# A change to a kernel

A Trainium2 kernel in Tile. Each change is traced through the code before it is run; then its result is given, and at the end why.

## The inputs

From the reference program:

~~~python
D_MODEL = 1024
BATCH = 1
SEQ = 256
DEPTH = 2
D_FF = 2816
EPS = 1e-6
FOURIER_GROUPS = 8
FOURIER_GROUP_DIM = 128
FOURIER_WIDTH = FOURIER_GROUPS * FOURIER_GROUP_DIM
DIL_PAIRS = ((128, 1), (512, 4), (2048, 16))
DIL_HEADS_PER_GROUP = 2
DIL_HEAD_DIM = 64
DIL_HEADS = DIL_HEADS_PER_GROUP * len(DIL_PAIRS)
DIL_WIDTH = DIL_HEADS * DIL_HEAD_DIM
DIL_OUT_WIDTH = DIL_HEADS_PER_GROUP * DIL_HEAD_DIM
DIFF_HEADS = 4
DIFF_HEAD_DIM = 64
DIFF_QK_WIDTH = DIFF_HEADS * 2 * DIFF_HEAD_DIM
DIFF_V_DIM = 2 * DIFF_HEAD_DIM
DIFF_V_WIDTH = DIFF_HEADS * DIFF_V_DIM
SUBLN_EPS = 1e-5
Q_BLOCK = 128
IN_WIDTH = FOURIER_WIDTH + 3 * DIL_WIDTH + 2 * DIFF_QK_WIDTH + DIFF_V_WIDTH
N_BRANCHES = 3
NUM_BUCKETS = 32
MAX_DISTANCE = 1024
N_BIAS_HEADS = DIL_HEADS + DIFF_HEADS
NEG_INF = -1e30
DEPTH_2 = 1
MOBA_HEADS = 8
MOBA_HEAD_DIM = 128
MOBA_WIDTH = MOBA_HEADS * MOBA_HEAD_DIM
MOBA_BLOCK = 256
MOBA_TOPK = 3
MOBA_QCHUNK = 32
ROPE_DIM = MOBA_HEAD_DIM // 4
ROPE_THETA = 500000.0
def setup_inputs(seed=0):
    out = dict(first_inputs(seed))
    for name, value in second_inputs(seed + 1).items():
        if name != "x":
            out[name + "_2"] = value
    return out
def setup_inputs(seed=0):
    import zlib
    import numpy as np
    out = dict(_drawn_inputs(seed))
    spreads = {}
    factors = {}
    for name, (base, spread) in spreads.items():
        noise = np.random.default_rng([zlib.crc32(name.encode()), seed]).standard_normal(out[name].shape)
        drawn = base * np.exp(spread * noise) if base else spread * noise
        out[name] = jnp.asarray(drawn.astype(out[name].dtype))
    for name, factor in factors.items():
        out[name] = (out[name] * factor).astype(out[name].dtype)
    return out
~~~

## The kernel

This version passes the check below. Parts that the changes do not touch are left out, as marked.

~~~python
import math
import numpy as np
import concourse.bacc as bacc
import concourse.bass as bass
import concourse.tile as tile
from concourse import mybir
from concourse.bass_utils import run_bass_kernel_spmd
FT = mybir.dt.float32
FR = mybir.dt.float32r
BF = mybir.dt.bfloat16
I32 = mybir.dt.int32
AF = mybir.ActivationFunctionType
OP = mybir.AluOpType
AX = mybir.AxisListType
PSUM = bass.MemoryType.PSUM
S, D, L = 256, 1024, 2
DFF = 2816
# ... lines 18 to 24 stand in the diff
def first_interleaved(w, blocks):
    return [ks(w, 4 * h, 4 * h + 4, a, b) for h in range(2) for a, b in blocks]
# ... lines 27 to 36 left out
    tiles = [(d, k, 512 * n, 512 * n + 512) for n in range(2) for k in range(22)]
# ... lines 38 to 69 left out
def dense_chunks():
    out = []
    for l in range(L):
        out += ffn_chunks(*(("w_ffn1_" + s, l) for s in ("gate", "up", "down")))
        out += mixer_chunks(l)
        out += ffn_chunks(*(("w_ffn2_" + s, l) for s in ("gate", "up", "down")))
    return out + second_chunks()
def width(chunk):
    return sum(c1 - c0 for _, _, c0, c1 in chunk)
def constants():
# ... lines 80 to 111 left out
    for i, h in enumerate(GLA_LEVELS):
        mid = t // (2 * h) * 2 * h + h
        ex[i] = np.where(t >= mid, (s >= mid) & (s <= t), (s > t) & (s < mid))
        mk[:, i] = (s // (2 * h) == t // (2 * h)) & (s % (2 * h) < h) & (t % (2 * h) >= h)
    ex[7], ex[8] = s > t, s <= t
# ... lines 117 to 123 stand in the diff
def cols(v):
    v = np.asarray(v)
    return np.ascontiguousarray(np.moveaxis(v.reshape(*v.shape[:-1], -1, 128), -1, 0))
def layout(a):
    o = {}
    parts = []
    for ch in dense_chunks():
        rows = [a[w][l][128 * k:128 * k + 128, c0:c1] for (w, l), k, c0, c1 in ch]
        parts.append(np.concatenate(rows, 1).ravel())
# ... lines 133 to 145 stand in the diff
    o["head"] = np.concatenate([np.eye(128, dtype=np.float32), gains.reshape(128, 48)], 1)
    o["g_final"] = np.ascontiguousarray(a["g_final"])
# ... lines 148 to 164 left out
def build(tc, I, out):
    nc = tc.nc
    I = {k[2:]: v for k, v in I.items()}
    V, A, T, G, SP = nc.vector, nc.scalar, nc.tensor, nc.gpsimd, nc.sync
    def pool(name, bufs, **kw):
        return tc.tile_pool(name=name, bufs=bufs, reuse_waits="tile", **kw)
    def bcast_row(ap, n, off=0):
        return bass.AP(tensor=ap.tensor, offset=ap.offset + off, ap=[[0, 128], [1, n]])
    def rep(ap, n, axis):
        dims = [list(d) for d in ap.ap]
        dims.insert(axis, [0, n])
        return bass.AP(tensor=ap.tensor, offset=ap.offset, ap=dims)
    opened = {}
    def enter(name, bufs, **kw):
        p = pool(name, bufs, **kw)
        opened[name] = p
        return p.__enter__()
# ... lines 182 to 187 left out
    ident, gains = head[:, :128], head[:, 128:].rearrange("p (a b) -> p a b", a=6)
# ... lines 189 to 199 left out
    tables = tc.dram_tile([128, 5120], FT, name="tables")
    poswgt = tc.dram_tile([2, 128, 2, NE], FT, name="poswgt")
# ... lines 202 to 219 stand in the diff
                    if parts == 2 and i == 0:
# ... lines 221 to 273 stand in the diff
        if scale is None:
            A.activation(hi, src, AF.Copy)
            V.tensor_tensor(lo, src, hi, OP.subtract)
        else:
            A.activation(hi, src, AF.Copy, scale=scale)
            V.scalar_tensor_tensor(lo, src, scale, hi, op0=OP.mult, op1=OP.subtract)
    def prod(ps, xh, xl, wh, wl, start, stop_):
        T.matmul(ps, lhsT=xh, rhs=wh, start=start, stop=False)
        T.matmul(ps, lhsT=xh, rhs=wl, start=False, stop=False)
        T.matmul(ps, lhsT=xl, rhs=wh, start=False, stop=stop_)
    def mm_tok(ps, X, klist, w, last, mid=None):
        n = len(klist) // 2
        for h in range(2):
            wh, wl = get()
# ... lines 288 to 294 left out
    def wide(p, X, lo=0, hi=8):
        wh, wl = get()
# ... lines 297 to 299 left out
    def rms_power(o, ss, scale, eps):
        V.tensor_scalar(o, ss, scale, eps, op0=OP.mult, op1=OP.add)
        n = o.shape[-1]
        G.tensor_tensor(o, o, mhalf[:, :n], op=OP.pow)
    dense = []
    off = 0
    for ch in dense_chunks():
# ... lines 307 to 320 stand in the diff
    stp = enter("stat", 5)
    xtp = [enter("xt", 1)]
    adp = enter("ada", 2)
    ad1 = enter("ada1", 1)
    psA = enter("psA", 6, space=PSUM)
    psT = enter("psT", 2, space=PSUM)
# ... lines 327 to 335 left out
    def side_steps():
        oh = ad1.tile([32, 512], FT, name="tb_oh", tag="acc")
# ... lines 338 to 351 left out
        G.dma_start(tables, bass.AP(tensor=table.tensor, offset=table.offset, ap=[[0, 128], [1, 5120]]))
        A.activation(c, c, AF.Silu)
        yield
        tiles = {}
        def load(i):
            if i < 96:
                s, k = divmod(i, 8)
                tiles[i] = adp.tile([128, 512], FT, name="ada_w")
                G.dma_start(tiles[i], I["ada"][s // 2, k][:, 512 * (s % 2):512 * (s % 2) + 512])
        load(0)
        load(1)
        for _ in range(3):
# ... lines 364 to 390 left out
        return (xtp[0].tile([128, 8, S], FR, name="xth"), xtp[0].tile([128, 8, S], FR, name="xtl"))
    def turned(src, k, n=2):
# ... lines 393 to 398 left out
    def make_xt(X, src, half, gcol=None, after=None):
# ... lines 400 to 437 left out
    def ffn(norm, following):
        X = norm.X
        with pool("ffn", 1) as fp, pool("ffw", 2) as fw:
# ... lines 441 to 446 left out
            for j in range(6):
# ... lines 448 to 453 left out
                def step(ps, lo, n):
                    mm_tok(ps, X, range(lo, lo + n), w, 7)
# ... lines 456 to 484 left out
            for c in range(22):
# ... lines 486 to 488 left out
                wh, wl = get()
# ... lines 490 to 504 left out
    class Steps:
        def __init__(self, units):
            self.todo, self.live = list(units), []
        def step(self):
            if self.todo:
                self.live.append(self.todo.pop(0))
            for u in list(self.live):
                if next(u, "end") == "end":
                    self.live.remove(u)
            return bool(self.todo or self.live)
# ... lines 515 to 521 stand in the diff
        mp = enter("mx", 1)
        qk = mp.tile([128, 14, S], FT, name="qk")
        bias_t = mp.tile([128, 4096], FT, name="bias", tag="bm")
        bias = bias_t[:, :3840].rearrange("p (a b) -> p a b", a=10)
        G.dma_start(bias, bass.AP(tensor=tables.tensor, offset=tables.offset + 127,
                                  ap=[[5119, 128], [512, 10], [1, 384]]))
        yaT = (mp.tile([128, 8, S], FR, name="yah"), mp.tile([128, 8, S], FR, name="yal"))
        rb = mp.tile([128, S], FT, name="rbc")
        lv = mp.tile([128, 4, 64], FT, name="lam_v")
        G.dma_start(lv, bass.AP(tensor=I["lam"].tensor, offset=I["lam"].offset + 256 * l,
                                ap=[[0, 128], [64, 4], [1, 64]]))
        sg = mp.tile([128, 1], FT, name="subln")
# ... lines 534 to 554 left out
        ps = [[bank("a") for _ in range(2)] for _ in range(2)]
# ... lines 556 to 624 left out
        def dil_unit(s, qt):
# ... lines 626 to 649 left out
            po = bank("dpv")
# ... lines 651 to 656 left out
        def diff_unit(h, qt):
# ... lines 658 to 660 left out
            for m in range(2):
                rows = slice(64 * m, 64 * m + 64)
                T.matmul(p[m][:, :256], lhsT=qk[rows, 6 + h, q], rhs=qk[rows, 10 + h], start=True, stop=True)
            lo = aw.tile([128, 2, 256], FT, name="flog", tag="lo")
# ... lines 665 to 684 left out
            if h == 0:
                yct[qt].append(vp.tile([128, 4, 128], FT, name="fon"))
            rc, ss, on = yct[qt]
            po = bank("fpv")
# ... lines 689 to 701 left out
            for i in range(4):
                T.transpose(pt[:, 128 * i:128 * i + 128], on[:, i], ident)
            split(ycT[0][:, :, q], ycT[1][:, :, q], pt.rearrange("p (a b) -> p a b", a=4), sg)
        def fin_b():
# ... lines 706 to 708 left out
            p = turned(ybn, 0, 1)
# ... lines 710 to 716 stand in the diff
                mm_tok(ps, X, chunk4(h), w, 7)
            for t in range(2):
                A.activation(v[:, t], ps[t][:, :w], AF.Copy, scale=norm.r[:, t:t + 1])
        def gate(j, dst):
            bg = zb.tile([128, 512], FT, name="bg")
            G.dma_start(bg, bcast_row(I["b_gate"], 512, 3072 * l + 512 * j))
            ps = [bank("z") for _ in range(2)]
# ... lines 724 to 751 left out
        for n in range(2):
            ps = [bank("yb") for _ in range(2)]
            wh, wl = get()
# ... lines 755 to 770 left out
        ps = [[bank("o") for _ in range(2)] for _ in range(2)]
# ... lines 772 to 797 left out
            self.xg = p.tile([128, 2, D], FT, name="xg")
# ... lines 799 to 820 left out
    def second_mixer(norm):
        leave("xt")
        p2 = enter("p2", 1)
        xtp[0] = enter("xt", 1)
        MB = enter("moba", 1)
        ra, rr = norm.rest()
        xg, gg, gex, gmask, gwt = norm.xg, norm.gg, norm.gex, norm.gmask, norm.gwt
        A1, B1 = norm.A1, ada["cols"][:, 0]
        xs = MB.tile([128, 2, D], FT, name="xs", tag="kT")
        X = new_xt()
# ... lines 831 to 868 left out
        def turn():
# ... lines 870 to 874 left out
        ps = [[bank("q") for _ in range(2)] for _ in range(2)]
# ... lines 876 to 889 left out
        def moba_unit(h):
# ... lines 891 to 912 left out
            po = bank("mpv")
            hs = slice(128 * h, 128 * h + 128)
# ... lines 915 to 917 left out
            for t in range(2):
                V.tensor_scalar(oa[:, t, hs], po[:, 128 * t:128 * t + 128], f[:, 4 + t:5 + t], None, op0=OP.mult)
        att = Steps([moba_unit(h) for h in range(8)])
        for dst in (kT, mv):
            for n in range(2):
                ps = [bank("kv") for _ in range(2)]
                for h in range(2):
                    mm_tok(ps, X, chunk4(h), 512, 7)
# ... lines 926 to 932 stand in the diff
                    for t in range(2):
                        A.activation(mv[:, t, 512 * n:512 * n + 512], ps[t], AF.Copy)
        turn()
        QK = p2.tile([128, 4, 2, S], FT, name="gqk", tag="r0")
        gv = p2.tile([128, 2, D], FT, name="gv", tag="r1")
        lg = (gg.tile([128, 2, 512], FR, name="lgh"), gg.tile([128, 2, 512], FR, name="lgl"))
        gl = gg.tile([17, S], FT, name="gl")
        V.memset(gl, 1.0)
        for g in range(0, 8, 2):
# ... lines 942 to 945 left out
            A.activation(QK[:, hh:hh + 2, 1 if g < 4 else 0], p.rearrange("p (a b) -> p a b", a=2), AF.Copy,
                         scale=sc if g < 4 else 1.0)
# ... lines 948 to 990 left out
        def gla_unit(h, t):
            tok = slice(128 * t, 128 * t + 128)
            E = gw.tile([128, 8, 128], FT, name="gE")
            for half in range(2):
                p = bank("gex")
                m = gex[:, 0:4] if half == 0 else gex[:, 4 + 4 * t:8 + 4 * t]
                m = m.rearrange("p a b -> p (a b)")
                for i in range(2):
                    T.matmul(p, lhsT=lg[i][:, t, 128 * h:128 * h + 128], rhs=m, start=i == 0, stop=i == 1)
                A.activation(E[:, 4 * half:4 * half + 4].rearrange("p a b -> p (a b)"), p, AF.Exp)
            for i, m in enumerate(GLA_LEVELS):
                q = QK[:, h, :, tok]
                v = bass.AP(tensor=q.tensor, offset=q.offset,
                            ap=[list(q.ap[0]), [2 * m, 64 // m], [S + m, 2], [1, m]])
                e = E[:, i].rearrange("p (b h r) -> p b h r", h=2, r=m)
                V.tensor_tensor(e, v, e, OP.mult)
            V.tensor_tensor(E[:, 7], QK[:, h, t, tok], E[:, 7], OP.mult)
            if t == 0:
                cross[h] = GP.tile([128, 128], FT, name="gcr")
                V.tensor_copy(cross[h], E[:, 7])
            yield
            Sc = gw.tile([128, 2, 128], FT, name="gS")
            p = [bank("gp"), bank("gp")]
            T.matmul(p[0][:, 0:128], lhsT=QK[:, h, 0, tok], rhs=QK[:, h, 1, tok], start=True, stop=True)
            for i in range(7):
                T.matmul(p[(i + 1) // 4][:, 128 * ((i + 1) % 4):128 * ((i + 1) % 4) + 128], lhsT=E[:, i], rhs=E[:, i],
                         start=True, stop=True)
            if t == 1:
                px = tbank()
                T.matmul(px[:, 0:128], lhsT=cross[h], rhs=E[:, 7], start=True, stop=True)
                A.activation(Sc[:, 1], px[:, 0:128], AF.Copy)
            V.tensor_tensor(Sc[:, 0], p[0][:, 0:128], ident, OP.mult)
            for i in range(7):
                V.copy_predicated(Sc[:, 0], gmask[:, i],
                                  p[(i + 1) // 4][:, 128 * ((i + 1) % 4):128 * ((i + 1) % 4) + 128])
            yield
            vs = slice(256 * h, 256 * h + 256)
            po = bank("go")
            T.matmul(po[:, :256], lhsT=Sc[:, 0], rhs=gv[:, t, vs], start=True, stop=t == 0)
            if t == 1:
                T.matmul(po[:, :256], lhsT=Sc[:, 1], rhs=gv[:, 0, vs], start=False, stop=True)
# ... lines 1032 to 1038 stand in the diff
            for h in range(2):
                mm_tok(ps, X, chunk4(h), 512, 7)
            if j < 2:
                for t in range(2):
                    A.activation(gr[:, t, 512 * j:512 * j + 512], ps[t], AF.Copy)
# ... lines 1044 to 1050 left out
        router = Router()
# ... lines 1052 to 1073 left out
        for n in range(2):
            for b, src in enumerate((oaT, obT)):
                ps = [bank("y") for _ in range(2)]
                for h in range(2):
# ... lines 1078 to 1082 left out
                    if n == 1 and b == 0 and h == 1:
                        router.bias()
# ... lines 1085 to 1087 left out
        ps = [[bank("o") for _ in range(2)] for _ in range(2)]
        router.place(z[:, :, D:], ob, m)
# ... lines 1090 to 1096 stand in the diff
                    make_xt(M, m, 1)
                if h == 1:
                    sl = slice(512 * n, 512 * n + 512)
                    for t in range(2):
                        V.tensor_tensor(z[:, t, sl], ps[n][t], router.gA[:, sl], OP.mult)
                        V.tensor_tensor(router.xa[:, t, sl], router.xa[:, t, sl], z[:, t, sl], OP.add)
                    if n:
                        router.turn(1)
                    for t in range(2):
# ... lines 1106 to 1113 stand in the diff
    class Router:
        def __init__(self):
            ep = enter("ep", 1, side="right")
            bp = enter("bp", 1, side="right")
            rt = enter("rt", 1, side="right")
            lt = enter("lt", 1)
            def load(p, name, src, shape):
                t = p.tile(shape, FT, name=name)
                G.dma_start(t, src)
                return t
            self.g1 = load(lt, "gate1", bcast_row(mods, D), [128, D])
            self.A2 = load(lt, "A2", bcast_row(mods, D, 2 * D), [128, D])
            self.n2 = load(lt, "n2", bcast_row(I["norm2"], D), [128, D])
            self.B2 = load(rt, "B2", bcast_row(mods, D, D), [128, D])
            self.wr = load(rt, "wr", I["router"], [128, 8, NE])
            self.br = load(rt, "br", bcast_row(I["b_router"], NE), [128, NE])
            self.b2 = rt.tile([128, 8], FT, name="b2")
            with nc.allow_non_contiguous_dma(reason="one row as columns"):
                G.dma_start(self.b2, bass.AP(tensor=mods.tensor, offset=mods.offset + D, ap=[[1, 128], [128, 8]]))
# ... lines 1133 to 1139 stand in the diff
            self.pos = ep.tile([128, 2, NE], FT, name="pos")
            self.wT = ep.tile([NE, 2, 128], FT, name="wgtT")
            self.most = ep.tile([1, 2], I32, name="most")
# ... lines 1143 to 1147 left out
            self.oh = bp.tile([128, 2, 256], FR, name="oh0")
# ... lines 1149 to 1159 left out
        def place(self, xa, hT, hn):
            self.xa, self.hn = xa, hn
            self.hT = hT.rearrange("p a (b c) -> p (a b) c", c=S)
            V.tensor_tensor(self.gA, self.g1, self.A2, OP.mult)
            for t in range(2):
                V.tensor_tensor(xa[:, t], x[:, t], self.A2, OP.mult)
# ... lines 1166 to 1169 left out
        def turn(self, n):
# ... lines 1171 to 1187 left out
        def choose(self):
            lgt, sel, m8, pos, den, h2, hn = self.lgt, self.sel, self.m8, self.pos, self.den, self.h2, self.hn
# ... lines 1190 to 1217 left out
            V.scalar_tensor_tensor(pos, p[:, :2 * NE].rearrange("p (a b) -> p a b", a=2), 1.0, sel,
                                   op0=OP.add, op1=OP.mult)
            V.tensor_scalar(pos, pos, -1.0, None, op0=OP.add)
            self.places(0, self.oh)
            rest(1)
            p = tbank()
            for t in range(2):
# ... lines 1225 to 1231 stand in the diff
                                rep(self.pos[:, t, 4 * g:4 * g + 4], SL, 2), rep(self.slots, 4, 1), OP.is_equal)
        def weigh(self):
            wgt, den = self.wgt, self.den
            for t in range(2):
                A.activation(wgt[:, t], self.lgt[:, t], AF.Exp, bias=self.nm[:, t:t + 1])
            V.tensor_tensor(wgt, wgt, self.sel, OP.mult)
            V.tensor_reduce(den[:, 0:2], wgt, axis=AX.X, op=OP.add)
            V.reciprocal(den[:, 2:4], den[:, 0:2])
            V.tensor_tensor(wgt, wgt, rep(den[:, 2:4], NE, 2), OP.mult)
# ... lines 1241 to 1247 stand in the diff
        ypp = enter("psY", 1, space=PSUM)
        php = enter("psH", 2, space=PSUM)
        pop = enter("psO", 1, space=PSUM)
        pfp = enter("psF", 1, space=PSUM)
# ... lines 1252 to 1289 stand in the diff
                    for t in range(2):
# ... lines 1291 to 1376 stand in the diff
        fin = []
        ss = sm.tile([128, 4], FT, name="ss")
        def gated_sum(t):
            for n in range(2):
                sl = slice(512 * n, 512 * n + 512)
                tmp = w2.tile([128, 512], FT, name="osb")
                V.tensor_tensor(tmp, y[t][n], fin[0][:, sl], OP.mult)
                V.tensor_tensor(x[:, t, sl], x[:, t, sl], tmp, OP.add)
                squares(n, t)
# ... lines 1386 to 1425 stand in the diff
        leave("psF", "psO", "psH", "psY")
        yp = enter("yout", 1)
# ... lines 1428 to 1434 stand in the diff
                V.tensor_tensor(r, ss[:, t:t + 1], ss[:, 2 + t:3 + t], OP.add)
                rms_power(r, r, 1.0 / D, 1e-5)
                if t:
                    V.tensor_tensor(ys[:, t], x[:, t], fin[1], OP.mult)
                    A.activation(ys[:, t], ys[:, t], AF.Copy, scale=r)
# ... lines 1440 to 1451 left out
    def rest(e, fp, f1, pp, h2, slots, g2):
        one = bass.ds(e, 1)
        def bk(name):
            return pp.tile([128, 512], FT, name=name, tag="r")
        def weights(src):
            w = fp.tile([128, 2048], FT, name="rw")
            SP.dma_start(w, src.rearrange("a p n -> (a p) n"))
            return w
# ... lines 1460 to 1465 left out
        for b in range(1, S // SL):
            ohf = f1.tile([128, 2, SL], FT, name="rohf")
            oh = f1.tile([128, 2, SL], FR, name="roh")
# ... lines 1469 to 1476 left out
            xg = f1.tile([128, 8, SL], FT, name="rxg")
            for k in range(8):
                p = bk("rx")
                for i in range(2):
                    for t in range(2):
                        T.matmul(p[:, :SL], lhsT=h2[i][:, t, 128 * k:128 * k + 128], rhs=oh[:, t],
                                 start=i + t == 0, stop=i + t == 2)
# ... lines 1484 to 1504 stand in the diff
                V.tensor_scalar(v, v, 7.0, None, op0=OP.min)
                sg = f1.tile([128, 4, SL], FT, name="rsg")
                A.activation(sg, v[:, 0:4], AF.Sigmoid, scale=1.702)
# ... lines 1508 to 1522 stand in the diff
                    T.matmul(p, lhsT=wt[:, t], rhs=os_, start=True, stop=True)
                    d = f1.tile([128, 512], FT, name="rd")
                    V.tensor_tensor(d, p, g2[:, sl], OP.mult)
                    V.tensor_tensor(x[:, t, sl], x[:, t, sl], d, OP.add)
    with tc.manual_schedule():
        st.start()
        n = Norm(gains[:, 0])
        side = side_steps()
# ... lines 1531 to 1539 left out
        for _ in side:
# ... lines 1541 to 1546 left out
def kernel(**inputs):
    arrays = layout({k: np.asarray(v) for k, v in inputs.items()})
    nc = bacc.Bacc("TRN2", target_bir_lowering=False, num_devices=1)
    I = {k: nc.dram_tensor(k, v.shape, mybir.dt.from_np(v.dtype), kind="ExternalInput").ap() for k, v in arrays.items()}
# ... lines 1551 to 1555 left out
~~~

## The check

Each version is built for the chip and then run in the instruction-level simulator with its race detector on. The run must end, and the outputs must be finite and agree with the reference within bounds. A version can fail by a data race, a semaphore race, a deadlock, NaN or inf, wrong values, a read of memory that it has not written, or a refusal by the build. The simulator fills memory that was never written with NaN and refuses most reads of bytes that still belong to an earlier tile. Tile gives a tile its slot at its first write; tiles of one tag take their slots in the order in which the code first writes them, while other ready work may be reordered; a deadlock over slots is found when the kernel is built.

## Change 1, to the kernel above

~~~diff
--- before.py
+++ after.py
@@ -18,7 +18,6 @@
 NE, SL = 32, 64
 NEG = -1e30
 RAW, HL = 3, 5
-OUT_ORDER = [*range(4 * NE - 3), 4 * NE - 2, 4 * NE - 3, 4 * NE - 1]
 GLA_LEVELS = [1, 2, 4, 8, 16, 32, 64]
 def ks(w, lo, hi, c0, c1):
     return [(w, k, c0, c1) for k in range(lo, hi)]
@@ -117,7 +116,6 @@
     c["gla_exp"] = np.ascontiguousarray(
         np.concatenate([ex[0:4], ex[4:8], ex[4:7], ex[8:9]]).transpose(1, 0, 2))
     c["gla_mask"] = mk
-    c["fold"] = np.concatenate([np.eye(64, dtype=f)] * 2)
     c["before"] = (s < t).astype(f)
     c["slots"] = np.ascontiguousarray(np.broadcast_to(np.arange(SL, dtype=f), (128, SL)))
     return c
@@ -133,13 +131,12 @@
     o["dense"] = np.concatenate(parts)
     o["ada"] = np.ascontiguousarray(a["w_ada_2"][0].reshape(8, 128, 6, 1024).transpose(2, 0, 1, 3))
     o["exp_in"] = np.ascontiguousarray(
-        a["w_exp_in_2"][0].reshape(NE, 2, 4, 128, 4, 256, 2).transpose(0, 4, 1, 3, 2, 6, 5)
-    ).reshape(NE, 4, 2, 128, 2048)
+        a["w_exp_in_2"][0].reshape(NE, 4, 2, 128, 2, 2, 256, 2).transpose(0, 4, 1, 3, 2, 5, 7, 6)
+    ).reshape(NE, 8, 128, 2048)
     o["exp_out"] = np.ascontiguousarray(
-        a["w_exp_out_2"][0].reshape(NE, 2, 4, 128, 2, 512).transpose(0, 4, 1, 3, 2, 5)
-    ).reshape(NE, 2, 2, 128, 2048)
+        a["w_exp_out_2"][0].reshape(NE, 4, 2, 128, 1024).transpose(0, 1, 3, 2, 4)).reshape(NE, 4, 128, 2048)
     o["exp_bias"] = np.ascontiguousarray(
-        a["b_exp_in_2"][0].reshape(NE, 2, 4, 128, 2).transpose(3, 0, 1, 4, 2)).reshape(128, NE, 16)
+        a["b_exp_in_2"][0].reshape(NE, 2, 2, 2, 128, 2).transpose(4, 0, 1, 5, 3, 2)).reshape(128, NE, 16)
     o["exp_bias_out"] = np.ascontiguousarray(a["b_exp_out_2"][0])
     o["x"] = np.ascontiguousarray(a["x"][0].reshape(2, 128, D).transpose(1, 0, 2))
     gains = cols(np.stack([a[n][l] for l in range(L) for n in ("g_ffn1", "g_mix", "g_ffn2")]))
@@ -202,18 +199,20 @@
     mods = tc.dram_tile([4, D], FT, name="mods")
     class Stream:
         def __init__(self, chunks, raw, hl):
-            self.ch, self.raw, self.hl = chunks, [(raw, "raw")] * RAW, [hl] * HL
+            self.ch, self.raw, self.hl = chunks, [(raw, f"raw{i}") for i in range(RAW)], [(hl, f"c{i}") for i in range(HL)]
+            self.units = [(i, h) for i in range(DENSE) for h in range(2)]
             self.d = self.c = self.u = self.step = 0
             self.R, self.C = {}, {}
-            self.pre, self.post = [], []
-            self.side = self.units = None
-            self.hold = False
+            self.todo = []
+            self.side = self.steps = self.last = None
+            self.T = {}
+        def place(self):
+            p, tag = self.raw.pop(0)
+            return (p, tag), p.tile([128, 2048], FT, name="raw", tag=tag)
         def load(self, parts=1):
-            if self.d < len(self.ch):
+            while self.raw and self.d < len(self.ch):
                 ap, w = self.ch[self.d]
-                p, tag = self.raw[0]
-                self.raw = self.raw[1:] + self.raw[:1]
-                r = p.tile([128, 2048], FT, name="raw", tag=tag)
+                self.T[self.d], r = self.place()
                 for i in range(parts):
                     sl = slice(w // parts * i, w // parts * (i + 1))
                     SP.dma_start(r[:, sl], ap[:, sl])
@@ -221,53 +220,64 @@
                         load_x(256, 512)
                 self.R[self.d] = r
                 self.d += 1
+                if self.d <= RAW:
+                    break
+        def done(self, i):
+            del self.R[i]
+            self.raw.append(self.T.pop(i))
+            self.load()
+        def more(self, p, tags):
+            for tag in tags:
+                self.raw.insert(0, (p, tag))
+                self.load()
+        def rows(self, srcs):
+            _, r = self.place()
+            for i, src in enumerate(srcs):
+                SP.dma_start(r[:, 1024 * i:1024 * i + 1024], src)
+            return r[:, :1024], r[:, 1024:]
         def convert(self):
-            i, h = divmod(self.c, 2)
+            i, h = self.units[self.c]
             r, w = self.R[i], self.ch[i][1] // 2
-            p = self.hl[self.c % len(self.hl)]
-            hi = p.tile([128, 1024], FR, name="wh")
-            lo = p.tile([128, 1024], FR, name="wl")
-            A.activation(hi[:, :w], r[:, h * w:h * w + w], AF.Copy)
-            V.tensor_tensor(lo[:, :w], r[:, h * w:h * w + w], hi[:, :w], OP.subtract)
+            p, tag = self.hl.pop(0)
+            self.hl.append((p, tag))
+            both = p.tile([128, 2048], FR, name="w", tag=tag)
+            hi, lo = both[:, :1024], both[:, 1024:]
+            r = r[:, h * w:h * w + w]
+            A.activation(hi[:, :w], r, AF.Copy)
+            V.tensor_tensor(lo[:, :w], r, hi[:, :w], OP.subtract)
             self.C[self.c] = (hi, lo)
             self.c += 1
             if h:
-                del self.R[i]
-                self.load()
-        def more(self, p, tags, once=False):
-            for tag in tags:
-                self.raw.insert(0, (p, tag))
-                self.load()
-                if once:
-                    self.raw.pop()
-        def due(self, q):
-            now = [f for n, f in q if n <= self.step]
-            q[:] = [(n, f) for n, f in q if n > self.step]
+                self.done(i)
+        def due(self):
+            now = [f for n, f in self.todo if n <= self.step]
+            self.todo = [(n, f) for n, f in self.todo if n > self.step]
             for f in now:
                 f()
-        def later(self, q, n, f):
-            q.append((self.step + n, f))
+        def later(self, n, f):
+            self.todo.append((self.step + n, f))
         def start(self):
             self.load(2)
             load_x(512, D)
             for _ in range(RAW - 1):
                 self.load()
-        def fill(self):
-            while self.c < min(self.u + len(self.hl), 2 * len(self.ch)):
+        def get(self):
+            while self.c < min(len(self.units), self.u + HL) and self.units[self.c][0] < self.d:
                 self.convert()
-        def get(self):
-            self.step += 1
-            self.due(self.pre)
-            if not self.hold:
-                self.fill()
-            self.due(self.post)
             if self.u % 2 == 0:
-                if self.units:
-                    self.units.step()
+                if self.steps:
+                    self.steps.step()
             elif self.side:
                 next(self.side, None)
             self.u += 1
             return self.C.pop(self.u - 1)
+        def whole(self):
+            if self.last is not None:
+                self.done(self.last)
+            self.last = DENSE if self.last is None else self.last + 1
+            self.step += 1
+            self.due()
+            return self.R[self.last]
     def get():
         return st.get()
     def split(hi, lo, src, scale=None):
@@ -307,14 +317,14 @@
         w = width(ch)
         dense.append((bass.AP(tensor=I["dense"].tensor, offset=I["dense"].offset + off, ap=[[w, 128], [1, w]]), w))
         off += 128 * w
-    for q in range(4 * NE + 5):
-        if q < 4 * NE:
-            dense += [(I["exp_in"][q // 4, q % 4, h], 2048) for h in range(2)]
-        if q >= 5:
-            e, j = divmod(OUT_ORDER[q - 5], 4)
-            dense.append((I["exp_out"][e, j // 2, j % 2], 2048))
-    raw = enter("raw", RAW)
-    hl = enter("hl", HL)
+    for q in range(2 * NE + 1):
+        if q < 2 * NE:
+            dense += [(I["exp_in"][q // 2, 4 * (q % 2) + m], 2048) for m in range(4)]
+        if q:
+            dense += [(I["exp_out"][(q - 1) // 2, 2 * ((q - 1) % 2) + m], 2048) for m in range(2)]
+    raw = enter("raw", 1)
+    hl = enter("hl", 1)
+    DENSE = len(dense_chunks())
     st = Stream(dense, raw, hl)
     sm = enter("small", 2)
     jk = enter("junk", 1)
@@ -515,7 +525,7 @@
         def finish(self):
             while self.step():
                 pass
-            st.units = None
+            st.steps = None
     def mixer(l, norm, next_gain):
         X = norm.X
         lam_init = 0.8 - 0.6 * math.exp(-0.3 * l)
@@ -710,7 +720,7 @@
             split(ybT[0][:, 0], ybT[1][:, 0], p[:, :S])
         att = Steps([diff_unit(h, qt) for qt in range(2) for h in range(4)] +
                     [dil_unit(s, qt) for qt in range(2) for s in range(2)] + [fin_b()])
-        st.units = att
+        st.steps = att
         for v, w in ((vc, 512), (vb, 384)):
             ps = [bank("v") for _ in range(2)]
             for h in range(2):
@@ -926,7 +936,7 @@
                     if h == 0:
                         turn()
                     if dst is mv and n == 0 and h == 0:
-                        st.units = att
+                        st.steps = att
                 if dst is kT:
                     rotate(ps, kT, n)
                 else:
@@ -1032,7 +1042,7 @@
             A.activation(ob[:, t, vs], po[:, :256], AF.Copy)
             junk = jk.tile([128, 512], BF, name="junk")
             A.activation(junk[:, :256], ob[:, t, vs], AF.Square, accum_out=obs[:, 4 * t + h:4 * t + h + 1])
-        att = st.units = Steps([gla_unit(h, t) for h in range(4) for t in range(2)])
+        att = st.steps = Steps([gla_unit(h, t) for h in range(4) for t in range(2)])
         zb = enter("zb", 2)
         for j in range(6):
             ps = [bank("z") for _ in range(2)]
@@ -1090,7 +1100,6 @@
         st.more(p2, ("r2", "r3", "r0", "r1"))
         for h in range(2):
             for n in range(2):
-                st.hold = h + n == 2
                 mm_tok(ps[n], M, chunk4(h), 512, 7,
                        mid=(lambda: router.turn(0)) if h and n else None)
                 if h == 0 and n == 0:
@@ -1106,8 +1115,8 @@
                         V.tensor_tensor(z[:, t, sl], ps[n][t], router.g1[:, sl], OP.mult)
                         V.tensor_tensor(x[:, t, sl], x[:, t, sl], z[:, t, sl], OP.add)
                     router.squares(n)
-        st.more(xtp[0], ("xth", "xtl"), once=True)
-        st.hold = False
+        st.more(hl, [f"c{i}" for i in range(HL)])
+        st.more(xtp[0], ("xtl", "xth"))
         router.choose()
         leave("lt", "gla")
         return router
@@ -1133,7 +1142,6 @@
             self.bo = load(bp, "bo", I["exp_bias_out"], [NE, D])
             self.slots = load(ep, "slots", I["slots"], [128, SL])
             self.before = load(ep, "before", I["before"], [128, 128])
-            self.fold = load(ep, "fold", I["fold"], [128, SL])
             self.ebias = load(ep, "ebias", I["exp_bias"], [128, NE, 16])
             self.h2 = (ep.tile([128, 2, D], FR, name="h2h"), ep.tile([128, 2, D], FR, name="h2l"))
             self.wgt = ep.tile([128, 2, NE], FT, name="wgt")
@@ -1225,7 +1233,6 @@
                 T.matmul(p[:, 0:NE], lhsT=ones, rhs=sel[:, t], start=t == 0, stop=t == 1)
             V.tensor_reduce(den[0:1, 0:1], p[0:1, 0:NE], axis=AX.X, op=OP.max)
             V.tensor_copy(self.most[:, 0:1], den[0:1, 0:1])
-            st.fill()
         def places(self, g, oh):
             for t in range(2):
                 V.tensor_tensor(oh[:, t].rearrange("p (a b) -> p a b", a=4),
@@ -1241,7 +1248,7 @@
             G.dma_start(poswgt[0], self.pos)
             G.dma_start(poswgt[1], wgt)
     def moe(router):
-        pos, wgt, h2, slots, fold, ebias = (getattr(router, n) for n in ("pos", "wgt", "h2", "slots", "fold", "ebias"))
+        wgt, h2, slots, ebias = (getattr(router, n) for n in ("wgt", "h2", "slots", "ebias"))
         w2 = enter("ew2", 2)
         actp = enter("act", 3)
         leave("rt", "psT", "psA")
@@ -1252,38 +1259,35 @@
         def hbank(name):
             return php.tile([128, 512], FT, name=name, tag="h")
         y = [[ypp.tile([128, 512], FT, name=f"y{t}{n}") for n in range(2)] for t in range(2)]
-        xgp = enter("xg", 1)
-        PRE, POST, later = st.pre, st.post, st.later
+        xgp = enter("xg", 2)
+        later = st.later
         class Group:
             def __init__(self, g):
                 self.g = g
                 self.oh = w2.tile([128, 2, 256], FR, name="oh") if g else router.oh
-                p, tags = ((xgp, ("xga", "xgb")), (xtp[0], ("xth", "xtl")))[g % 2]
-                self.x = [p.tile([128, 4, 4, 2, SL], FR, name="xgt", tag=tag) for tag in tags]
+                self.x = xgp.tile([128, 8, 4, SL], FT, name="xgt")
                 self.w = w2.tile([128, 4, 2, 128], FT, name="ohw")
-                self.todo = [lambda k=k: later(PRE, 1, self.gather(k)) for k in range(8 if g else 0)] + \
+                self.todo = [lambda k=k: self.gather(k, hbank("gat")) for k in range(0, 8 if g else 0, 2)] + \
                             [lambda e=e: self.weights(e) for e in (0, 2)]
                 if g:
                     router.places(g, self.oh)
-            def gather(self, k, p=None):
-                p = hbank("gat") if p is None else p
-                for i in range(2):
-                    for t in range(2):
-                        T.matmul(p[:, 256 * i:256 * i + 256], lhsT=h2[i][:, t, 128 * k:128 * k + 128],
-                                 rhs=self.oh[:, t], start=t == 0, stop=t == 1)
-                return lambda: A.activation(self.x[k // 4][:, k % 4].rearrange("p e c s -> p c e s"),
-                                            p.rearrange("p (c e s) -> p c e s", c=2, e=4), AF.Copy)
-            def pair(self, k):
-                for f in [self.gather(i, y[i % 4 // 2][i % 2]) for i in (k, k + 1)]:
-                    f()
+            def gather(self, k, p):
+                for b in range(2):
+                    sl = slice(128 * (k + b), 128 * (k + b) + 128)
+                    for i in range(2):
+                        for t in range(2):
+                            T.matmul(p[:, 256 * b:256 * b + 256], lhsT=h2[i][:, t, sl], rhs=self.oh[:, t],
+                                     start=i + t == 0, stop=i + t == 2)
+                A.activation(self.x[:, k:k + 2].rearrange("p k e s -> p (k e s)"), p, AF.Copy)
             def weights(self, e):
                 ds_ = []
                 for t in range(2):
                     d = w2.tile([128, 2, 2, SL], FT, name="wdup")
-                    oh = self.oh[:, t].rearrange("p (a b) -> p a b", a=4)[:, e:e + 2]
-                    wg = rep(wgt[:, t, 4 * self.g + e:4 * self.g + e + 2], SL, 2)
-                    for c in range(2):
-                        G.tensor_tensor(d[:, :, c], oh, wg, OP.mult)
+                    oh = self.oh[:, t].bitcast(FT)
+                    for i in range(2):
+                        n = 4 * self.g + e + i
+                        A.activation(d[:, i], rep(oh[:, SL * (e + i):SL * (e + i + 1)], 2, 1), AF.Copy,
+                                     scale=wgt[:, t, n:n + 1])
                     ds_.append(d)
                 def turn():
                     p = hbank("wts")
@@ -1291,86 +1295,64 @@
                         for i in range(2):
                             T.transpose(p[:, 256 * i + 128 * t:256 * i + 128 * t + 128],
                                         ds_[t][:, i].rearrange("p a b -> p (a b)"), ident)
-                    later(PRE, 1, lambda: A.activation(self.w[:, e:e + 2].rearrange("p a b c -> p (a b c)"), p,
-                                                       AF.Copy))
-                later(POST, 6, turn)
+                    A.activation(self.w[:, e:e + 2].rearrange("p a b c -> p (a b c)"), p, AF.Copy)
+                later(1, turn)
             def step(self):
                 if self.todo:
                     self.todo.pop(0)()
-        def flush():
-            while PRE or POST:
-                st.step += 1
-                st.due(PRE)
-                st.due(POST)
         grp = {0: Group(0)}
-        for k in (0, 2):
-            grp[0].pair(k)
-        act, osb = {}, {}
-        def combine(e, n, t):
-            T.matmul(y[t][n], lhsT=grp[e // 4].w[:, e % 4, t], rhs=osb[e, n], start=e == 0, stop=e == NE - 1)
-        def hidden(e, j):
+        act, osb, pos_ = {}, {}, {}
+        def combine(e):
+            for t in range(2):
+                for n in range(2):
+                    r = slice(64 * n, 64 * n + 64)
+                    T.matmul(y[t][n], lhsT=grp[e // 4].w[r, e % 4, t], rhs=osb[e][r], start=e == 0, stop=e == NE - 1)
+        def both(ps, x, w, c, start, stop_):
+            for n in range(2):
+                T.matmul(ps[64 * n:64 * n + 64], lhsT=x, rhs=w[:, 1024 * c + 512 * n:1024 * c + 512 * n + 512],
+                         start=start, stop=stop_)
+        def hidden(e, a, between):
             X = grp[e // 4].x
             ph = hbank("hid")
-            for h in range(4):
-                wh, wl = get()
-                if e + j == 0 and h in (1, 2):
-                    grp[0].pair(2 * h + 2)
-                for i in range(2):
-                    k = 2 * h + i
-                    lhs = X[k // 4][:, k % 4, e % 4].rearrange("p c s -> p (c s)")
-                    T.matmul(ph, lhsT=lhs, rhs=wh[:, 512 * i:512 * i + 512], start=k == 0, stop=False)
-                    T.matmul(ph, lhsT=lhs, rhs=wl[:, 512 * i:512 * i + 512], start=False, stop=k == 7)
+            for m in range(4):
+                if e + a == 0 and m < 3:
+                    grp[0].gather(2 * m + 2, y[(m + 1) // 2][(m + 1) % 2])
+                w = st.whole()
+                for c in range(2):
+                    both(ph, X[:, 2 * m + c, e % 4], w, c, m + c == 0, m + c == 4)
+                between()
             hs = w2.tile([128, 512], FT, name="hs")
-            later(PRE, 1, lambda: A.activation(hs, ph, AF.Copy))
-            later(POST, 3 if e < NE - 1 or j < 3 else 2, lambda: folded(e, j, hs))
-        pfs = {}
-        def folded(e, j, hs):
-            if j % 2 == 0:
-                pfs[0] = pfp.tile([128, 8, SL], FT, name="pf")
-            pf = pfs[0]
+            A.activation(hs, ph, AF.Copy)
+            later(2, lambda: activate(e, a, hs))
+        def activate(e, a, hs):
+            pf = pfp.tile([128, 8, SL], FT, name="pf")
             for c in range(4):
-                T.matmul(pf[:, 4 * (c // 2) + 2 * (j % 2) + c % 2], lhsT=hs[:, 128 * c:128 * c + 128], rhs=fold,
-                         start=True, stop=True)
-            if j % 2 == 0:
-                return
-            hf = j // 2
+                T.transpose(pf[:, 2 * c:2 * c + 2].rearrange("p a b -> p (a b)"), hs[:, 128 * c:128 * c + 128], ident)
             v = w2.tile([128, 8, SL], FT, name="v")
-            V.tensor_tensor(v, pf, rep(ebias[:, e, 8 * hf:8 * hf + 8], SL, 2), OP.add)
+            V.tensor_tensor(v, pf, rep(ebias[:, e, 8 * a:8 * a + 8], SL, 2), OP.add)
             V.tensor_scalar(v[:, 0:4], v[:, 0:4], 7.0, None, op0=OP.min)
+            sg = w2.tile([128, 4, SL], FT, name="sg")
+            A.activation(sg, v[:, 0:4], AF.Sigmoid, scale=1.702)
             V.tensor_scalar(v[:, 4:8], v[:, 4:8], 7.0, -7.0, op0=OP.min, op1=OP.max)
             V.scalar_tensor_tensor(v[:, 4:8], v[:, 4:8], 1.0, v[:, 0:4], op0=OP.add, op1=OP.mult)
-            sg = w2.tile([128, 4, SL], FT, name="sg")
-            hi, lo = (act[e][:, 4 * hf:4 * hf + 4, i] for i in range(2))
-            d = 3 if e < NE - 1 or j < 3 else 2
-            later(PRE, d, lambda: A.activation(sg, v[:, 0:4], AF.Sigmoid, scale=1.702))
-            later(POST, d, lambda: V.tensor_tensor(v[:, 4:8], v[:, 4:8], sg, OP.mult))
-            later(PRE, 2 * d, lambda: A.activation(hi, v[:, 4:8], AF.Copy))
-            later(POST, 2 * d, lambda: V.tensor_tensor(lo, v[:, 4:8], hi, OP.subtract))
-        pos_ = {}
-        def outputs(e, j):
-            n, kh = divmod(j, 2)
-            if kh == 0:
-                pos_[n] = pop.tile([128, 512], FT, name="po") if e < NE - 1 or n == 0 else hbank("po")
-            po = pos_[n]
-            for h in range(2):
-                wh, wl = get()
-                for i in range(2):
-                    k = 4 * kh + 2 * h + i
-                    lhs = act[e][:, k].rearrange("p c s -> p (c s)")
-                    T.matmul(po, lhsT=lhs, rhs=wh[:, 512 * i:512 * i + 512], start=k == 0, stop=False)
-                    T.matmul(po, lhsT=lhs, rhs=wl[:, 512 * i:512 * i + 512], start=False, stop=k == 7)
-            if kh:
-                osb[e, n] = w2.tile([128, 512], FT, name="osb")
+            V.tensor_tensor(act[e][:, 4 * a:4 * a + 4], v[:, 4:8], sg, OP.mult)
+        def outputs(e, m):
+            if m == 0:
+                pos_[0] = pop.tile([128, 512], FT, name="po")
+            po = pos_[0]
+            w = st.whole()
+            for c in range(2):
+                both(po, act[e][:, 4 * (m // 2) + 2 * c + m % 2], w, c, m + c == 0, m + c == 4)
+            if m == 3:
+                osb[e] = w2.tile([128, 512], FT, name="osb")
+                A.activation(osb[e], po, AF.Copy)
                 if e < NE - 1:
-                    later(PRE, 1, lambda: A.activation(osb[e, n], po, AF.Copy))
-                    later(POST, 3, lambda: [combine(e, n, t) for t in range(2)])
-                else:
-                    A.activation(osb[e, n], po, AF.Copy)
+                    later(2, lambda: combine(e))
         def bias_part():
             p = hbank("wT")
             for t in range(2):
                 T.transpose(p[:NE, 128 * t:128 * t + 128], wgt[:, t], ident)
-            later(PRE, 1, lambda: A.activation(router.wT.rearrange("p a b -> p (a b)"), p[:NE, :256], AF.Copy))
+            A.activation(router.wT.rearrange("p a b -> p (a b)"), p[:NE, :256], AF.Copy)
         def bias_sum(t):
             for n in range(2):
                 T.matmul(y[t][n], lhsT=router.wT[:, t], rhs=router.bo[:, 512 * n:512 * n + 512], start=False, stop=False)
@@ -1386,40 +1368,41 @@
         def squares(n, t):
             junk = jk.tile([128, 512], BF, name="junk")
             A.activation(junk, x[:, t, 512 * n:512 * n + 512], AF.Square, accum_out=ss[:, 2 * n + t:2 * n + t + 1])
-        for q in range(4 * NE + 5):
-            e, j = divmod(q, 4)
+        grp[0].gather(0, y[0][0])
+        for q in range(2 * NE + 1):
+            e, a = divmod(q, 2)
+            g = e // 4 + 1
             if q == 1:
                 router.weigh()
-            if q == 17:
-                later(POST, 1, bias_part)
-            if q in (20, 22):
-                later(POST, 1, lambda: bias_sum(q // 2 - 10))
-            if q == 12:
+            if q == 6:
                 count = nc.values_load(router.most[:, 0:1], min_val=0, max_val=S,
                                        skip_runtime_bounds_check_because="a count of at most S tokens")
-            if q == 26:
+            if q == 9:
+                later(1, bias_part)
+            if q in (10, 11):
+                later(1, lambda: bias_sum(q - 10))
+            if q == 13:
                 leave("bp")
-                fp = enter("fin", 1, side="right")
-                for src in (bcast_row(mods, D, 3 * D), bcast_row(I["final_norm"], D)):
-                    fin.append(fp.tile([128, D], FT, name=f"fin{len(fin)}"))
-                    G.dma_start(fin[-1], src)
+            if q == 2 * NE:
+                fin.extend(st.rows((bcast_row(mods, D, 3 * D), bcast_row(I["final_norm"], D))))
+            def between():
+                if q in (2, 3):
+                    grp[0].step()
+                if e % 4 >= 1 and g < NE // 4:
+                    grp[g].step()
             if e < NE:
-                if j == 0:
-                    act[e] = actp.tile([128, 8, 2, SL], FR, name="act")
-                hidden(e, j)
-            if q >= 5:
-                outputs(*divmod(OUT_ORDER[q - 5], 4))
-            if q in (2, 3):
-                grp[0].step()
-            g = e // 4 + 1
-            if e % 4 >= 1 and g < NE // 4:
-                grp[g].step()
-            elif e % 4 == 0 and j == 3 and g < NE // 4:
-                grp[g] = Group(g)
-        flush()
-        for t in range(2):
-            for n in range(2):
-                combine(NE - 1, n, t)
+                if e % 4 == 1 and a == 0 and g < NE // 4:
+                    grp[g] = Group(g)
+                if a == 0:
+                    act[e] = actp.tile([128, 8, SL], FT, name="act")
+                hidden(e, a, between)
+            if q:
+                for m in range(2):
+                    outputs((q - 1) // 2, 2 * ((q - 1) % 2) + m)
+        while st.todo:
+            st.step += 1
+            st.due()
+        combine(NE - 1)
         for t in range(2):
             gated_sum(t)
         leave("xg", "act", "ew2", "xt", "p2")
@@ -1428,7 +1411,7 @@
         ys = yp.tile([128, 2, D], FT, name="ys")
         fp = enter("rest", 2)
         f1 = enter("rest1", 1)
-        pp = enter("psR", 2, space=PSUM)
+        pp = enter("psR", 4, space=PSUM)
         def final():
             for t in range(2):
                 r = sm.tile([128, 1], FT, name="rfin")
@@ -1484,21 +1467,19 @@
                 V.tensor_copy(xg[:, k], p[:, :SL])
             ac = f1.tile([128, 8, SL], FT, name="rac")
             hs = f1.tile([SL, 2, 512], FT, name="rhs")
-            for j in range(4):
-                p = bk("rh")
-                for h in range(2):
-                    w = weights(I["exp_in"][one, j, h])
+            for hf in range(2):
+                ps = [bk("rh") for _ in range(2)]
+                for m in range(4):
+                    w = weights(I["exp_in"][one, 4 * hf + m])
                     for i in range(4):
-                        k = 4 * h + i
-                        T.matmul(p[:SL, :], lhsT=xg[:, k], rhs=w[:, 512 * i:512 * i + 512], start=k == 0, stop=k == 7)
-                V.tensor_copy(hs[:, j % 2], p[:SL, :])
-                if j % 2 == 0:
-                    continue
-                hf = j // 2
+                        k = 2 * m + i // 2
+                        T.matmul(ps[i % 2][:SL, :], lhsT=xg[:, k], rhs=w[:, 512 * i:512 * i + 512], start=k == 0, stop=k == 7)
+                for jj in range(2):
+                    V.tensor_copy(hs[:, jj], ps[jj][:SL, :])
                 pf = bk("rf")
                 for jj in range(2):
                     for c in range(4):
-                        o = 4 * (c // 2) + 2 * jj + c % 2
+                        o = 2 * c + jj
                         T.transpose(pf[:, SL * o:SL * o + SL], hs[:, jj, 128 * c:128 * c + 128], ident[:SL, :SL])
                 v = f1.tile([128, 8, SL], FT, name="rv")
                 V.tensor_tensor(v, pf.rearrange("p (a b) -> p a b", a=8), rep(eb[:, 8 * hf:8 * hf + 8], SL, 2), OP.add)
@@ -1508,15 +1489,15 @@
                 V.tensor_scalar(v[:, 4:8], v[:, 4:8], -7.0, 1.0, op0=OP.max, op1=OP.add)
                 V.tensor_tensor(v[:, 4:8], v[:, 4:8], v[:, 0:4], OP.mult)
                 V.tensor_tensor(ac[:, 4 * hf:4 * hf + 4], v[:, 4:8], sg, OP.mult)
+            ps = [bk("ro") for _ in range(2)]
+            for m in range(4):
+                w = weights(I["exp_out"][one, m])
+                for i in range(4):
+                    T.matmul(ps[i % 2][:SL, :], lhsT=ac[:, 4 * (m // 2) + 2 * (i // 2) + m % 2],
+                             rhs=w[:, 512 * i:512 * i + 512], start=m + i // 2 == 0, stop=m + i // 2 == 4)
             for n in range(2):
-                p = bk("ro")
-                for h in range(2):
-                    w = weights(I["exp_out"][one, n, h])
-                    for i in range(4):
-                        k = 4 * h + i
-                        T.matmul(p[:SL, :], lhsT=ac[:, k], rhs=w[:, 512 * i:512 * i + 512], start=k == 0, stop=k == 7)
                 os_ = f1.tile([SL, 512], FT, name="ros")
-                V.tensor_copy(os_, p[:SL, :])
+                V.tensor_copy(os_, ps[n][:SL, :])
                 sl = slice(512 * n, 512 * n + 512)
                 for t in range(2):
                     p = bk("rc")
~~~

### Trace

1. Hunks in order.
 - `OUT_ORDER` and `fold` go.
 - `exp_in`, `exp_out`, `exp_bias` are laid out anew.
 - `Stream`: slots become `(pool, tag)` pairs with `place`, `done`, `rows`, `whole`; one todo list; `hl` tiles become one [128,2048] tile.
 - The chunk list becomes four `exp_in` and two `exp_out` chunks per half expert. `raw` and `hl` have bufs 1 with tags raw0-2, c0-4.
 - `st.units` becomes `st.steps`; `hold` goes; `more` now gives `hl` and `xt` slots to the weights.
 - `Router` loses `fold` and a `fill`.
 - `moe`: fp32 weights used directly, column halves at PSUM partitions 0 and 64, K=64 combines, new timings, `fin` taken from a raw slot.
 - `rest`: new indices, psR with 4 banks.

2. Do layout and consumer agree? `exp_in` has axes m,c,p,a,n,f,gu, stored as index 4a+m and column 1024c+512n+256gu+f. `both` reads `w[:, 1024 * c + 512 * n:...]` against `X[:, 2 * m + c, e % 4]`, so row block 2m+c matches. `ph` rows 64n+s hold columns 256gu+128b+p. Transposing 128-column piece 2gu+b into `pf[:, 2 * c:2 * c + 2]` gives index 4gu+2b+n. `exp_bias` is transposed to p,e,a,gu,b,n: 8a+4gu+2b+n, equal. `act` index 4a+2b+n holds feature 512a+256n+128b+p. `exp_out` block m is 256 rows, so m=2a+n and c=b; the read `4 * (m // 2) + 2 * c + m % 2` is 4a+2b+n. The pairing is exact.

3. Same test for `rest`: i=2c+n, so k=`2 * m + i // 2` and bank `ps[i % 2]` is n. `o = 2 * c + jj` gives the same index, and `ac[:, 4 * (m // 2) + 2 * (i // 2) + m % 2]` matches. Start is at k=0 for i=0,1; stop is at k=7 for i=2,3 of m=3. Each n has its own bank.

4. Does `both` break accumulation? Two groups share one bank, `ps[0:64]` and `ps[64:128]`. The Trainium skill (PSUM) says `first_mm` clears only the quadrants written, so n=1 clears quadrants 2 and 3 only. m+c==0 occurs only at (0,0) and m+c==4 only at (3,1). The skill also allows different column tiles in one bank. In `gather`, b=0 finishes its group before b=1 starts; the clear removes bits and leaves the data.

5. Are chunks consumed in load order? Per q: four `exp_in`, then from q=1 two `exp_out` of q-1; the loop calls `whole` four times in `hidden`, then twice for `outputs((q - 1) // 2, 2 * ((q - 1) % 2) + m)`. At q=64 only expert 31, m=2,3 remain. Total 256+128=384.

6. Does the dense phase run? `start` loads chunks 0, 1, 2, each stopped by `if self.d <= RAW: break`. `get` converts to unit u+4, at most five units against five `hl` tags; unit u+4 takes the slot of u-1, whose matmuls were already written. `done` after the second half refills one slot. `steps` replaces `units` at every printed use.

7. Could `fin` land in a pool closed before `final` reads `fin[1]`? `leave(... "xt", "p2")` comes first. Slots must be counted. Before the last loop, u=2(DENSE-4) and c=u+4, so chunks DENSE-2, DENSE-1 and DENSE+0 sit in raw. `more(p2, ...)` takes relative chunks 1-4. Converting the last two dense chunks puts 5 and 6 into raw slots. `hl` then takes 7-11, and `xt` 12 and 13: 14 slots, rotating FIFO. Chunk 383 enters the slot of 369. At q=64, 4+63*6=382 `whole` calls have been made, so chunks through 380 are done and the free list begins with chunk 370's slot. 370-364=6, a raw slot. `raw` is not in the printed `leave` list. The list has 11 entries, so `pop(0)` succeeds.

8. Are borrowed tiles the right size and free? `xth` is 8*256*4 = 8 KiB, `hl` 8 KiB, `raw` 8 KiB. The `hl` and `xt` loads are written after the last `mm_tok`, so they follow earlier readers through Tile's slot waits. SP loads in consumption order, so no later load precedes a needed one.

9. Timing. `activate(e, a)` is due two steps after `hidden`: during the second output `whole` of the same q, or at q=1's second `whole` for q=0. Outputs of that half come in q+1. For q=63 it runs before q=64. `combine(e)` comes due in the second `whole` of the next q; `combine(NE - 1)` follows `osb[31]` directly. `weigh` at q=1 precedes `weights` at q=2; `turn` comes one step later, before `combine(0)` at q=3. Late-bound `q` in `bias_sum(q - 10)` is read in the same iteration: 0 and 1. `wT` is filled at q=9. `bp` closes at q=13, after `bo` and the first `oh`.

10. Group trips: group 1 is made at q=2, with six todos against 24 `between` calls. Gather 0 of group 0 precedes the loop; 2, 4, 6 precede the m=1, 2, 3 reads, using y banks before `combine(0)` starts them.

11. Can tag `h` deadlock? `hid` holds one bank through four chunks while several `gat` and `wts` tiles use the other, each evacuated by an immediate ACT copy. Slots come from a free pool, so the short tiles reuse the free one. Banks: 4 y + 2 h + po + pf = 8. `po` is evacuated at even q, before the next odd q writes it.

12. Row tiles: `combine` uses rows 0-63 for `y[t][0]` and rows 64-127 for `y[t][1]`, so neighbouring matmuls target different banks. `bias_sum` writes `y[t][1]` from K=32 at row 0. The skill says different row tiles must not access one bank at the same time. At q=11 it is due at the first `whole`, `combine(4)` at the second; four K=128 matmuls of `both` lie between, and the skill has matmuls start and complete in program order. What clears the pair is that K=32 and K=64 are different tiling modes: the skill (PSUM) gives the error for different row tiles of one tiling mode.

13. Operands: both matmul sides fp32, or both float32r in `gather`; K=64 operands both start at partition 64. The `scale=` [128,1] pointer is legal on ACT, and the `rep` view is [128,2,64]. `d` duplicates each slot on both 64-row halves, which `w[r, ...]` needs.

14. Space: `raw`, `hl` and `xg` stay at 24, 40 and 16 KiB; `act` shrinks by 6 KiB; `fold` and `fin` go. Unprinted closing lines cannot be tested for a reference to `fin`.

15. No fault was met. The riskiest new access is `fin[1]` read after pools close; the count to slot 6, a raw slot, closes it. Next is the row-tile change on `y[t][1]`, closed by step 12. The forecast is that the version passes.

Verdict before the run: it passes the check (chance of passing: 80 in 100).

### Result

The version passed the check.

## Why change 1 passed

A near version deadlocked:

~~~text
DeadlockException: Deadlock detected!
Tile wts_13024 (needed by I-13025, InstMatmult from kernel.py::1302) is waiting for a slot of tag 'h' of pool 'psH' (bufs=2); all of that tag's slots are held by gat_13012, hid_12999.
Tile xgt_12994 (needed by I-13021, InstActivation from kernel.py::1287) is waiting for a slot of tag 'xth' of pool 'xt' (bufs=1); all of that tag's slots are held by raw_12787.
Tile raw_13050 (needed by I-13051, InstDMACopy from kernel.py::218) is waiting for a slot of tag 'c4' of pool 'hl' (bufs=1); all of that tag's slots are held by raw_12783.
If the tiles on a line above must be live at the same time, raise bufs= for their tag or give some of them another tag.
[cut]
~~~

From that version to this one:

~~~diff
--- before.py
+++ after.py
@@ -206,5 +206,5 @@
             self.todo = []
             self.side = self.steps = self.last = None
-            self.T, self.once = {}, set()
+            self.T = {}
         def place(self):
             p, tag = self.raw.pop(0)
@@ -225,12 +225,8 @@
         def done(self, i):
             del self.R[i]
-            p = self.T.pop(i)
-            if p not in self.once:
-                self.raw.append(p)
-                self.load()
-        def more(self, p, tags, once=False):
+            self.raw.append(self.T.pop(i))
+            self.load()
+        def more(self, p, tags):
             for tag in tags:
-                if once:
-                    self.once.add((p, tag))
                 self.raw.insert(0, (p, tag))
                 self.load()
@@ -1121,6 +1117,5 @@
                     router.squares(n)
         st.more(hl, [f"c{i}" for i in range(HL)])
-        st.more(xtp[0], ("xtl",))
-        st.more(xtp[0], ("xth",), once=True)
+        st.more(xtp[0], ("xtl", "xth"))
         router.choose()
         leave("lt", "gla")
@@ -1265,5 +1260,5 @@
             return php.tile([128, 512], FT, name=name, tag="h")
         y = [[ypp.tile([128, 512], FT, name=f"y{t}{n}") for n in range(2)] for t in range(2)]
-        xgp = enter("xg", 1)
+        xgp = enter("xg", 2)
         later = st.later
         class Group:
@@ -1271,6 +1266,5 @@
                 self.g = g
                 self.oh = w2.tile([128, 2, 256], FR, name="oh") if g else router.oh
-                p, tag = ((xgp, "xg"), (xtp[0], "xth"))[g % 2]
-                self.x = p.tile([128, 8, 4, SL], FT, name="xgt", tag=tag)
+                self.x = xgp.tile([128, 8, 4, SL], FT, name="xgt")
                 self.w = w2.tile([128, 4, 2, 128], FT, name="ohw")
                 self.todo = [lambda k=k: self.gather(k, hbank("gat")) for k in range(0, 8 if g else 0, 2)] + \
~~~

The fragile place is where group 1's `xgt` gets its bytes. At q=2 the first `between()` runs `grp[0].weights(0)`, which queues `turn`, and then runs `grp[1].gather(0, hbank("gat"))`, while `hid` holds the other `h` bank. The next `whole()` runs `turn`, which needs an `h` bank.

The gather's ACT copy must therefore finish first, and its target must be free. Here `xgp = enter("xg", 2)` with `self.x = xgp.tile(...)` gives group 1 the untouched second slot. Group 2, made at q=10, takes group 0's slot, last read at q=7.

The near version put odd groups in `xth`, after lending `xth` to the stream. By count that held relative chunk 13, the fourth weight chunk of q=2, so it is likely `raw_12787`. The message closes the cycle: the `xgt_12994` copy waits for `raw_12787`; `wts_13024` waits for `gat_13012` and `hid_12999`; the matmuls that would free `raw_12787` and finish `hid` come later on TensorE, in program order. `raw_13050`, waiting for `c4` (likely relative chunk 11), is a consequence.

The deciding rule, a tile waiting for its tag's slot, comes from the message; TensorE's order comes from the kernel's `with tc.manual_schedule():`. Lending `xtl` and `xth` to weights remains in the passing version, but no `xgt` competes for them.

The trace in hindsight. Step 11 decided it, but only partly: it asked about an `h` deadlock and closed it with "each evacuated by an immediate ACT copy", without checking that the copy's target `xgt` has a free slot. Step 14 counts `xg` only as space. Step 13 is false in "K=64 operands both start at partition 64": `r = slice(64 * n, 64 * n + 64)` starts at 0 for n=0 and 64 for n=1. The counts of 14 slots, 382 calls, 11 free entries and slot 6 recount correctly. Step 14 left the unprinted closing lines open; the pass settles that doubt in the simulator. Step 12's row-tile separation on `y[t][1]` was not run on a chip.

To carry over. When a change lends a pool slot to a weight stream, check whether another tile of that tag is first written before the lent chunk's last read, and whether the PSUM bank waiting on that write blocks the matmuls that would free it.
